# A change to a kernel

A Trainium2 kernel in Tile. Each change is traced through the code before it is run; then its result is given, and at the end why.

## The inputs

From the reference program:

~~~python
D_MODEL = 1024
BATCH = 1
SEQ = 1024
DEPTH = 1
DEC_BATCH = 8
DEC_SEQ = 1
PAST_LEN = 8192
PAGE_SIZE = 128
BRANCH_W = D_MODEL // 2
N_BRANCH = 3
CONV_W = 3
CONV_GROUPS = 8
CHUNK = 128
SGU_HEADS = 8
SGU_HEAD_DIM = BRANCH_W // SGU_HEADS
POOL_WINDOWS = (2, 4, 8, 16)
POOL_GROUPS = len(POOL_WINDOWS)
POOL_GROUP_DIM = BRANCH_W // POOL_GROUPS
POOL_BUF = max(POOL_WINDOWS) - 1
EPS = 1e-6
IN_SIZES = (BRANCH_W, BRANCH_W, BRANCH_W, BRANCH_W,
            BRANCH_W, BRANCH_W, BRANCH_W,
            BRANCH_W, BRANCH_W,
            D_MODEL, D_MODEL, D_MODEL)
IN_COLS = sum(IN_SIZES)
IN_SPLITS = [int(s) for s in np.cumsum(IN_SIZES)[:-1]]
kernel_name = 'hybrid_conv_sgu_pool_decoder_step'
_first_inputs = setup_inputs
_narrow_inputs = setup_inputs
~~~

The reference program's inputs, by name, type and shape:

~~~text
x_prompt: float32 [1, 1024, 1024]
x_sample: float32 [8, 1, 1024]
c_prompt: float32 [1, 1024]
c_sample: float32 [8, 1024]
state_conv: float32 [1, 8, 2, 512]
state_pool: float32 [1, 8, 15, 512]
w_ada: float32 [1, 1024, 3072]
b_ada: float32 [1, 3072]
norm_g: float32 [1, 1024]
w_in: float32 [1, 1024, 7680]
conv_w: float32 [1, 3, 512]
conv_b: float32 [1, 512]
lnv_g: float32 [1, 512]
lnv_b: float32 [1, 512]
sgu_w: float32 [1, 8, 128, 128]
sgu_b: float32 [1, 8, 128]
pool_w: float32 [1, 4, 128, 128]
pool_b: float32 [1, 512]
pool_scale: float32 [1, 512]
w_branch: float32 [1, 3, 512, 1024]
w_out: float32 [1, 1024, 1024]
final_g: float32 [1024]
~~~

## The kernel

This version passes the check below. Parts that the changes do not touch are left out, as marked.

~~~python
from contextlib import ExitStack
import numpy as np
import concourse.bass as bass
import concourse.tile as tile
from concourse import mybir
from concourse._compat import with_exitstack
from concourse.masks import make_identity
F32 = mybir.dt.float32
F32R = mybir.dt.float32r
AF = mybir.ActivationFunctionType
ALU = mybir.AluOpType
AX = mybir.AxisListType
P = 128
D = 1024
W = 512
SEQ = 1024
NS = 8
T = SEQ + NS
CN = 344
NC = T // CN
KD = D // P
KW = W // P
NH = 8
# ... lines 24 to 35 stand in the diff
@with_exitstack
def hybrid_step_kernel(ctx: ExitStack, tc: tile.TileContext, ins, outs):
    nc = tc.nc
    ctx.enter_context(tc.manual_schedule())
    cp = ctx.enter_context(tc.tile_pool(name="const", bufs=1))
# ... lines 41 to 50 stand in the diff
    def split(src, hi, lo):
        A_.activation(hi, src, AF.Copy)
        V.tensor_tensor(lo, src, f32(hi), ALU.subtract)
# ... lines 54 to 57 left out
    def chunk(c):
        return slice(c * CN, (c + 1) * CN)
# ... lines 60 to 64 left out
    final_g = pk[:, 104:112]
# ... lines 66 to 73 left out
    invc = cp.tile([P, 16], F32, name="invc")
# ... lines 75 to 84 left out
    Ac = cp.tile([P, KD, 9], F32, name="Ac")
    Sc = cp.tile([P, KD, 9], F32, name="Sc")
    gt = cp.tile([P, KD, 9], F32, name="gt")
    hs = cp.tile([P, KD, 32], F32, name="hs")
    G_.memset(hs, 0.0)
# ... lines 90 to 102 stand in the diff
        t = [S3(f"ada{k}_{h}", 4, 256) for h in range(2)]
        for h in range(2):
            Q.dma_start(t[h], ins["ada"][k, :, 4 * h : 4 * h + 4, :])
        return t
    def load_w1(k):
        t = S(f"w1r{k}", NG1 * P)
# ... lines 109 to 115 stand in the diff
            if k == KD - 1:
                V.tensor_tensor(sq, xk[k], xk[k], ALU.mult)
            else:
                A_.activation(sq, xk[k], AF.Square)
            if k % 2:
                V.tensor_tensor(sq, sq, prev, ALU.add)
                row_sums(ps, sq, n, nb, k == 1, k == KD - 1)
                warm_up(2 if k < 5 else 0)
# ... lines 124 to 130 stand in the diff
        if c == 1:
            A_.activation(sq, xk[k], AF.Square)
        else:
# ... lines 134 to 153 left out
    def spread(name, dg, n, nb):
        bs = n // nb
        ps = PS(f"sp{name}")
# ... lines 157 to 194 stand in the diff
        n = len(ks)
        for i in range(n + 2):
            if i < n:
# ... lines 198 to 202 left out
    def ada_mm(k, t):
        ps = PS(f"pada{k}")
        for r in range(2):
            for g in range(4):
                kk = 4 * r + g
# ... lines 208 to 212 left out
    def ada_tr(k, sb, ps):
# ... lines 214 to 216 left out
        V.tensor_reduce(s, ps.rearrange("p (h g j) -> p h j g", h=2, g=4)[:, :, 0:9, :],
                        axis=AX.X, op=ALU.add)
# ... lines 219 to 227 left out
    def warm_up(n):
        ps = PS("warm") if n else None
        for i in range(n):
# ... lines 231 to 236 stand in the diff
    w1r[1] = load_w1(1)
    ss0 = sum_squares(x0)
    dg0 = rstd(0, ss0)
# ... lines 240 to 247 left out
    acc1 = [PS(f"g1_{m}") for m in range(NG1)]
# ... lines 249 to 252 left out
    slots = [(k, m) for k in range(2, KD) for m in (0, 2, 4)]
    for i in range(KD):
        at(*slots[i + 1], lambda i=i: add_square(1, i, xs[1], acc_q))
        at(5, 3, lambda i=i: add_square(2, i, xs[2], acc_q))
# ... lines 257 to 260 left out
    def mm3(o, k, f, cols, start, stop):
        PE.matmul(o, lhsT=w1hi[k][:, f], rhs=hhi[k][:, cols], start=start, stop=False)
        PE.matmul(o, lhsT=w1hi[k][:, f], rhs=hlo[k][:, cols], start=False, stop=False)
        PE.matmul(o, lhsT=w1lo[k][:, f], rhs=hhi[k][:, cols], start=False, stop=stop)
    for k in range(KD):
# ... lines 266 to 272 left out
        for m in range(NG1):
# ... lines 274 to 279 left out
                build_h(0, [k + 1])
            if m == NG1 // 2:
                if k + 2 < KD:
# ... lines 283 to 295 stand in the diff
                return
            st["raw"] = S(f"{name}r", parts * kk * P)
            Q.dma_start(st["raw"], src)
        def spl():
            if "hi" in st:
                return
            st["hi"] = S(f"{name}h", parts * kk * P, F32R)
            st["lo"] = S(f"{name}l", parts * kk * P, F32R)
            split(st["raw"], st["hi"], st["lo"])
        def mm():
            rhi, rlo = rhs()
            ps = [PS(f"{name}{idx}p{c}") for c in range(NC)]
            for k in range(kk):
# ... lines 309 to 311 left out
                for c in range(NC):
                    PE.matmul(ps[c][:, :CN], lhsT=st["hi"][:, f], rhs=rlo[k][:, chunk(c)], start=False, stop=False)
                for c in range(NC):
# ... lines 315 to 321 stand in the diff
        wjob(name, ins["win"][n_w[0]], 1, KD, h_ops, post)
        n_w[0] += 1
# ... lines 324 to 338 stand in the diff
            A_.activation(sgb[m - KW][:, c0 : c0 + n], ps[:, :n], AF.Silu)
# ... lines 340 to 346 stand in the diff
                if m0 == 2:
                    xs["d2"] = rstd(2, acc_q[2])
                if m0 == 4:
# ... lines 350 to 353 left out
            for k in range(KD):
                for m in (m0, m0 + 1):
                    f = slice(m * P, (m + 1) * P)
                    mm3(st[m][:, :n], k, f, slice(c0, c0 + n), k == 0, k == KD - 1)
# ... lines 358 to 372 stand in the diff
    def bv_dma():
        bv["raw"] = []
        for i in range(4):
            t = S3(f"bvr{i}", 2, W)
# ... lines 377 to 385 stand in the diff
        Q.dma_start(bv["g"][:, 0, :], ins["lnv_g"].partition_broadcast(P))
        Q.dma_start(bv["g"][:, 1, :], ins["lnv_b"].partition_broadcast(P))
        bv["ws"] = S3("ws", NH, P)
        Q.dma_start(bv["ws"], ins["wsT"])
        G_.affine_select(out=bv["ws"], in_=bv["ws"], pattern=[[0, NH], [1, P]], compare_op=ALU.is_ge,
                         fill=0.0, base=0, channel_multiplier=-1)
        bv["bias"] = S3("sgub", 4, P)
        bv["w00"] = cp.tile([P, 4], F32, name="w00")
        for e in range(2):
            rows = slice(64 * e, 64 * e + 64)
            Q.dma_start(bv["bias"][rows], ins["sgu_b"].rearrange("(g e) t -> e g t", e=2)[e].partition_broadcast(64))
# ... lines 397 to 403 stand in the diff
                whi, wlo = bv["hi"][k // 2][:, k % 2, :], bv["lo"][k // 2][:, k % 2, :]
                lh, ll = hhi[k][:, cols], hlo[k][:, cols]
                PE.matmul(ps, lhsT=lh, rhs=whi, start=k == 0, stop=False)
                PE.matmul(ps, lhsT=lh, rhs=wlo, start=False, stop=False)
                PE.matmul(ps, lhsT=ll, rhs=whi, start=False, stop=k == KD - 1)
        def post():
            if i % 2 == 0:
                bv["v", i // 2] = S3(f"v{i // 2}", 2, W)
            v_stat(i, bv["v", i // 2][:, i % 2, :], st["ps"], P)
            if i in (3, 7):
# ... lines 414 to 423 stand in the diff
        V.bn_stats(b6[:n], v)
        V.bn_aggr(vstat[:n, i, :], b6[:n])
    def v_rsqrt(i0, m, n):
# ... lines 427 to 432 left out
    def v_norm(i, v, rs, n):
        V.tensor_scalar(v, v, vstat[:n, i, 0:1], rs, ALU.subtract, ALU.mult)
        V.tensor_tensor(v, v, bv["g"][:n, 0, :], ALU.mult)
        V.tensor_tensor(v, v, bv["g"][:n, 1, :], ALU.add)
    def v_norm_t(i):
# ... lines 438 to 445 stand in the diff
            for g in range(4):
                kk = 4 * r + g
                PE.matmul(ps[32 * g : 32 * g + 32, :], lhsT=hs[:, kk, :], rhs=bv["raw"][kk // 2][:, kk % 2, :],
# ... lines 449 to 452 left out
    def bvs_sum():
        bv["ps"] = PS("bvs2")
        PE.matmul(bv["ps"][:NS], lhsT=sel, rhs=bv["vp"], start=True, stop=True)
    def bvs_post():
        bv["vs"] = S("vs", W)[:NS]
# ... lines 458 to 464 stand in the diff
            for hf in range(2):
                ps = st[hf] = PS(f"mix{g}_{hf}")
                for c in range(4):
                    ch = 4 * hf + c
                    for e in range(2):
                        v = bv["v", ch // 2][:, ch % 2, g * P + 64 * e : g * P + 64 * e + 64]
                        PE.matmul(ps[64 * e : 64 * e + 64, c * P : (c + 1) * P], lhsT=v,
                                  rhs=bv["ws"][:, 2 * g + e, :], start=True, stop=True)
            st["s"] = PS(f"vsT{g}")
            PE.transpose(st["s"][:, :NS], bv["vs"][:, g * P : (g + 1) * P], ident[:NS, :NS])
        def post():
            for hf in range(2):
# ... lines 477 to 491 stand in the diff
    cnew_p = cp.tile([P, 4, 2], F32, name="cnew_p")
    cnew_s = cp.tile([P, 4, NS, 2], F32, name="cnew_s")
    pnew_p = cp.tile([P, 4, 15], F32, name="pnew_p")
    pnew_s = cp.tile([P, 4, NS, 15], F32, name="pnew_s")
    conv_w = lambda j, t: pk2[:, 3 * j + t : 3 * j + t + 1]
    conv_b = pk2[:, 12:16]
    pool_b = pk2[:, 16:20]
    pool_s = pk2[:, 20:24]
    def small_dma():
        Q.dma_start(pk2, ins["pk2"])
        Q.dma_start(stc, ins["stc"])
# ... lines 503 to 594 stand in the diff
                    a = acc[m] = S(f"acc{m}", T)
                    for c in range(NC):
                        V.tensor_tensor(a[:, chunk(c)], ps[c], s[:, chunk(c)], ALU.mult)
                else:
                    for c in range(NC):
                        V.tensor_tensor(s[:, chunk(c)], ps[c], s[:, chunk(c)], ALU.mult)
# ... lines 601 to 612 stand in the diff
            st["raw"] = [S3(f"gr{b}_{i}", 2, 512) for i in range(4)]
            for i in range(4):
                Q.dma_start(st["raw"][i], ins["ada_g"][:, 2 * i : 2 * i + 2, 512 * b : 512 * b + 512])
        def mm():
            ps = PS(f"pg{b}")
            for r in range(2):
                for g in range(4):
                    kk = 4 * r + g
                    PE.matmul(ps[32 * g : 32 * g + 32, :], lhsT=sc[:, kk, :], rhs=st["raw"][kk // 2][:, kk % 2, :],
                              start=r == 0, stop=r == 1)
            st["p"] = S(f"gp{b}", 512)
            A_.activation(st["p"], ps, AF.Copy)
            st["raw"] = None
        def mm2():
            ps = PS(f"pgt{b}")
            for i in range(4):
                PE.transpose(ps[:, i * P : (i + 1) * P], st["p"][:, i * P : (i + 1) * P], ident)
            s = sm.tile([P, 4, 9], F32, tag="gs", name=f"gs{b}")
# ... lines 631 to 673 stand in the diff
            st["raw"] = S(f"wor{k}", D)
            Q.dma_start(st["raw"], ins["wo"][k])
        def spl():
            wo_h[k] = S(f"woh{k}", D, F32R)
            wo_l[k] = S(f"wol{k}", D, F32R)
            split(st.pop("raw"), wo_h[k], wo_l[k])
            if k == 1:
                split_first(EARLY)
        def mm():
            if k + EARLY + 1 < KD:
                split_first(k + EARLY + 1)
# ... lines 685 to 731 stand in the diff
                ssq[c] = ssq[c], sq
    def o_norm(c):
        c0, n, nb = OC[c]
        ps = PS(f"ss_o{c}")
        row_sums(ps, ssq[c][0], n, nb, True, False)
        row_sums(ps, ssq[c][1], n, nb, False, True)
        ssq[c] = rsqrt_mean(f"o{c}", ps, n, nb)
    def o_out(c):
# ... lines 740 to 769 stand in the diff
            if f == 3:
                o_out(c - 1)
    o_norm(len(OC) - 1)
    o_out(len(OC) - 1)
def kernel(x_prompt, x_sample, c_prompt, c_sample, state_conv, state_pool, w_ada, b_ada, norm_g, w_in, conv_w,
# ... lines 775 to 779 left out
    state_conv, state_pool, w_ada, b_ada, norm_g, w_in, conv_w, conv_b, lnv_g, lnv_b = (
# ... lines 781 to 783 left out
    final_g = np.asarray(final_g)
    xp, xs = x_prompt[0], x_sample[:, 0]
    def cols(v):
        return v.reshape(-1, P).T
# ... lines 788 to 794 left out
    t = {n: tiles(off[n], 4) for n in ("ab", "ac", "ah", "ag", "bg", "cx", "cg")}
# ... lines 796 to 832 left out
    ins = {n[3:]: nc.dram_tensor(n, a.shape, mybir.dt.from_np(a.dtype), kind="ExternalInput").ap()
           for n, a in arrays.items()}
    outs = {n: nc.dram_tensor(f"out_{n}", s, F32, kind="ExternalOutput").ap() for n, s in shapes.items()}
# ... lines 836 to 850 left out
~~~

## The check

Each version is built for the chip and then run in the instruction-level simulator with its race detector on. The run must end, and the outputs must be finite and agree with the reference within bounds. A version can fail by a data race, a semaphore race, a deadlock, NaN or inf, wrong values, a read of memory that it has not written, or a refusal by the build. The simulator fills memory that was never written with NaN and refuses most reads of bytes that still belong to an earlier tile. Tile gives a tile its slot at its first write; tiles of one tag take their slots in the order in which the code first writes them, while other ready work may be reordered; a deadlock over slots is found when the kernel is built.

## Change 1, to the kernel above

~~~diff
--- before.py
+++ after.py
@@ -24,12 +24,15 @@
 EPS = 1e-6
 SLOT = 1040
 NSLOT = 47
-LOOKDMA = 3
-LOOKSPLIT = 2
 NG1 = 6
 EARLY = 2
-GC = ((0, 416, 4), (416, 360, 4), (776, 256, 2))
-OC = ((0, 388, 4), (644, 388, 4), (388, 256, 2))
+HP, HS = SEQ // 2, NS // 2
+H = HP + HS
+HC = H // 2
+GC = ((0, 416, 4), (416, 356, 4), (772, 252, 2), (SEQ, NS, 1))
+QC = ((0, 416, 4, None), (416, 360, 4, 96), (776, 256, 2, 252))
+OC = ((128, 388, 4), (644, 388, 4), (0, 256, 2))
+OE = 128
 WIN = (2, 4, 8, 16)
 def f32(ap):
     return ap.bitcast(F32)
@@ -41,10 +44,19 @@
     sp = ctx.enter_context(tc.tile_pool(name="slots", bufs=NSLOT))
     sm = ctx.enter_context(tc.tile_pool(name="small", bufs=2))
     pp = ctx.enter_context(tc.tile_pool(name="psum", bufs=8, space=bass.MemoryType.PSUM))
+    dp = ctx.enter_context(tc.tile_pool(name="spill", bufs=1, space=bass.MemoryType.DRAM))
     def S(name, cols=SLOT, dt=F32, rows=P):
         return sp.tile([rows, cols], dt, tag="T", name=name)
     def S3(name, a, b, dt=F32):
         return sp.tile([P, a, b], dt, tag="T", name=name)
+    def DR(name):
+        return dp.tile([P, T], F32, tag=name, name=name)
+    def halves(ap):
+        return ap.rearrange("p (h t) -> p h t", h=2)
+    def samples(ap):
+        return halves(ap)[:, :, HP:H]
+    def by_half(ap):
+        return ap.rearrange("p (h t) -> p h t", h=2)
     def PS(name):
         return pp.tile([P, 512], F32, tag="ps", name=name)
     V, A_, G_, PE, Q = nc.vector, nc.scalar, nc.gpsimd, nc.tensor, nc.sync
@@ -90,13 +102,21 @@
     hhi = [S(f"hhi{k}", T, F32R) for k in range(KD)]
     hlo = [S(f"hlo{k}", T, F32R) for k in range(KD)]
     xs, rs_ = {}, {}
+    xsm = cp.tile([P, KD, NS], F32, name="xsm")
     def load_x(c, k0=0, k1=KD):
-        n = GC[c][1]
+        n, at_ = QC[c][1], QC[c][3]
         xk = xs.setdefault(c, {})
         for k in range(k0, k1, SLOT // n):
             q = min(SLOT // n, k1 - k)
             t = S3(f"x{c}_{k}", q, n)
-            Q.dma_start(t, ins[f"xT{c}"][:, k : k + q, :])
+            src = ins[f"xT{c}"][:, k : k + q, :]
+            if at_ is None:
+                Q.dma_start(t, src)
+            else:
+                Q.dma_start(t[:, :, 0:at_], src[:, :, 0:at_])
+                if at_ + HS < n:
+                    Q.dma_start(t[:, :, at_ + HS : n], src[:, :, at_ : n - HS])
+                G_.tensor_copy(t[:, :, at_ : at_ + HS], xsm[:, k : k + q, HS * (c - 1) : HS * c])
             xk |= {k + i: t[:, i, :] for i in range(q)}
         return xk
     def load_ada(k):
@@ -109,7 +129,7 @@
         Q.dma_start(t, ins["w1"][k])
         return t
     def sum_squares(xk):
-        n, nb = GC[0][1:]
+        n, nb = QC[0][1:3]
         ps = PS("ss0")
         for k in range(KD):
             sq = S(f"sq0_{k}", n)
@@ -124,7 +144,7 @@
             prev = sq
         return ps
     def add_square(c, k, xk, acc):
-        n = GC[c][1]
+        n = QC[c][1]
         if k == 0:
             acc[c] = S(f"sqa{c}", n)
         sq = sm.tile([P, 512], F32, tag="sq", name=f"sq{c}_{k}")[:, :n] if k else acc[c]
@@ -157,38 +177,40 @@
         PE.matmul(ps[:, :n], lhsT=ones[:bs, :], rhs=dg[:bs, :n], start=True, stop=True)
         return ps[:, :n]
     def rstd(c, src):
-        n, nb = GC[c][1:]
+        n, nb = QC[c][1:3]
         if c:
             ps = PS(f"ss{c}")
             row_sums(ps, src, n, nb, True, True)
             src = ps
         return rsqrt_mean(f"x{c}", src, n, nb)
     def rstd_all(c, dg):
-        n, nb = GC[c][1:]
+        n, nb = QC[c][1:3]
         ps = spread(f"x{c}", dg, n, nb)
         r = S(f"rB{c}", n)
         A_.activation(r, ps, AF.Copy)
         return r
     def h_norm(c, k):
-        m = GC[c][1]
+        m = QC[c][1]
         th = S(f"th{c}_{k}", 2 * m)
         V.tensor_tensor(th[:, :m], xs[c][k], rs_[c], ALU.mult)
         return th
     def h_mod(c, k, th):
-        c0, m, _ = GC[c]
+        c0, m, _, at_ = QC[c]
         t, h = th[:, :m], th[:, m:]
-        n = m if c < NC - 1 else m - NS
         if c == 0:
-            V.tensor_scalar(h[:, :n], t[:, :n], Ac[:, k, 0:1], Sc[:, k, 0:1], ALU.mult, ALU.add)
+            V.tensor_scalar(h, t, Ac[:, k, 0:1], Sc[:, k, 0:1], ALU.mult, ALU.add)
         else:
-            A_.activation(h[:, :n], t[:, :n], AF.Identity, scale=Ac[:, k, 0:1], bias=Sc[:, k, 0:1])
-        if n < m:
-            V.tensor_tensor(h[:, n:], t[:, n:], Ac[:, k, 1:9], ALU.mult)
-            V.tensor_tensor(h[:, n:], h[:, n:], Sc[:, k, 1:9], ALU.add)
-            V.tensor_copy(hs[:, k, 0:NS], h[:, n:])
+            for a, b in ((0, at_), (at_ + HS, m)):
+                if a < b:
+                    A_.activation(h[:, a:b], t[:, a:b], AF.Identity, scale=Ac[:, k, 0:1], bias=Sc[:, k, 0:1])
+            s = slice(at_, at_ + HS)
+            j = HS * (c - 1)
+            V.tensor_tensor(h[:, s], t[:, s], Ac[:, k, 1 + j : 1 + j + HS], ALU.mult)
+            V.tensor_tensor(h[:, s], h[:, s], Sc[:, k, 1 + j : 1 + j + HS], ALU.add)
+            V.tensor_copy(hs[:, k, j : j + HS], h[:, s])
         A_.activation(hhi[k][:, c0 : c0 + m], h, AF.Copy)
     def h_lo(c, k, th):
-        c0, m, _ = GC[c]
+        c0, m = QC[c][:2]
         V.tensor_tensor(hlo[k][:, c0 : c0 + m], th[:, m:], f32(hhi[k][:, c0 : c0 + m]), ALU.subtract)
     def build_h(c, ks):
         th = {}
@@ -231,6 +253,7 @@
             PE.matmul(ps[:, :P], lhsT=ones, rhs=ones, start=True, stop=True)
     warm_up(13)
     x0 = load_x(0)
+    Q.dma_start(xsm, ins["xT3"])
     ada = {0: load_ada(0)}
     w1r = {0: load_w1(0)}
     ada[1] = load_ada(1)
@@ -283,13 +306,23 @@
                     sb[k + 2] = ada_mm(k + 2, ada.pop(k + 2))
             for f_ in todo.get((k, m), ()):
                 f_()
-            mm3(acc1[m][:, : GC[0][1]], k, f, slice(0, GC[0][1]), k == 0, k == KD - 1)
+            mm3(acc1[m][:, : QC[0][1]], k, f, slice(0, QC[0][1]), k == 0, k == KD - 1)
     jobs = []
+    behind = []
     class Job:
-        def __init__(self, dma=None, split=None, mm=None, post=None):
+        def __init__(self, dma=None, split=None, mm=None, post=None, dur=0.0, ahead=(34.0, 23.0)):
             self.dma, self.split, self.mm, self.post = dma, split, mm, post
+            self.dur, self.ahead = dur, ahead
             jobs.append(self)
-    def wjob(name, src, parts, kk, rhs, post, share=None, idx=0):
+    def later(cost, f):
+        behind.append((cost, f))
+    def do_behind(us=None):
+        while behind and (us is None or us > 0):
+            cost, f = behind.pop(0)
+            f()
+            if us is not None:
+                us -= cost
+    def wjob(name, src, parts, kk, rhs, post, share=None, idx=0, ahead=(34.0, 23.0)):
         st = share if share is not None else {}
         def dma():
             if "raw" in st:
@@ -315,7 +348,7 @@
                     PE.matmul(ps[c][:, :CN], lhsT=st["lo"][:, f], rhs=rhi[k][:, chunk(c)], start=False,
                               stop=k == kk - 1)
             st["ps", idx] = [p[:, :CN] for p in ps]
-        Job(dma, spl, mm, lambda: post(st["ps", idx]))
+        Job(dma, spl, mm, lambda: post(st["ps", idx]), dur=kk * NC * 3 * 0.157, ahead=ahead)
     h_ops = lambda: (hhi, hlo)
     n_w = [0]
     def win_job(name, post):
@@ -324,15 +357,132 @@
     def evac(dst, ps, func):
         for c in range(NC):
             A_.activation(dst[:, chunk(c)], ps[c], func)
+    y_d = {(br, j): DR(f"yd{br}_{j}") for br in range(3) for j in range(KW)}
+    sig_d = {(br, m): DR(f"sd{br}_{m}") for br in range(3) for m in range(KD)}
     def finish_y(y, br, j):
-        yhi[br, j] = S(f"yh{br}_{j}", T, F32R)
-        ylo[br, j] = S(f"yl{br}_{j}", T, F32R)
-        split(y, yhi[br, j], ylo[br, j])
-    yhi, ylo = {}, {}
+        Q.dma_start(y_d[br, j], y)
+    tt = {}
+    def t_sums(k):
+        a, b = S(f"ha{k}", T), S(f"hb{k}", T)
+        G_.tensor_tensor(a, f32(hhi[k]), f32(hlo[k]), ALU.add)
+        G_.tensor_tensor(b, f32(hhi[k + 4]), f32(hlo[k + 4]), ALU.add)
+        if k % 2 == 0:
+            tt["f", k // 2] = S3(f"t1f{k}", 2, H)
+        t1 = tt["f", k // 2][:, k % 2, :]
+        V.tensor_tensor(t1, a[:, H:], a[:, :H], ALU.subtract)
+        t3 = b[:, H:]
+        V.tensor_tensor(t3, b[:, H:], a[:, H:], ALU.subtract)
+        t2 = a[:, :H]
+        V.tensor_tensor(t2, t3, a[:, :H], ALU.add)
+        t4 = b[:, :H]
+        V.tensor_tensor(t4, b[:, :H], t2, ALU.subtract)
+        return t3, t2, t4
+    def t_split(n, k, t):
+        o = tt[n, k] = S3(f"t{n}_{k}", 2, H, F32R)
+        split(t, o[:, 0, :], o[:, 1, :])
+    def t_jobs(k):
+        st = {}
+        later(3.0, lambda: st.update(t=t_sums(k)))
+        for i, n in enumerate((3, 2, 4)):
+            later(0.7, lambda i=i, n=n: t_split(n, k, st["t"][i]))
+    def t1_split():
+        for k in range(KW):
+            split(tt["f", k // 2][:, k % 2, :], hhi[k][:, H:], hlo[k][:, H:])
+        del tt["f", 0], tt["f", 1]
+    def b_block(n, k, cols):
+        if n in ("B11", "T1"):
+            c = slice(cols.start + H * (n == "T1"), cols.stop + H * (n == "T1"))
+            return hhi[k][:, c], hlo[k][:, c]
+        if n in ("B21", "B22"):
+            c = slice(cols.start + H * (n == "B22"), cols.stop + H * (n == "B22"))
+            return hhi[k + KW][:, c], hlo[k + KW][:, c]
+        return tt[n, k][:, 0, cols], tt[n, k][:, 1, cols]
+    def pair_jobs(name, n1, n2, post, o1=None, after=None):
+        st = {}
+        cs = [slice(i * HC, (i + 1) * HC) for i in range(2)]
+        def dma():
+            for x, n in (("a", n1), ("b", n2)):
+                st[x] = S(f"{name}{x}", KD * P)
+                Q.dma_start(st[x], ins["win"][n])
+        def spl(i, src):
+            def f():
+                a, b = st["a"], st["b"]
+                if i == 1:
+                    s = st["s"] = S3(f"{name}s", 2, W)
+                    V.tensor_tensor(s[:, 0, :], b[:, :W], b[:, W:], ALU.add)
+                    V.tensor_tensor(s[:, 1, :], s[:, 0, :], a[:, :W], ALU.subtract)
+                if i == 4:
+                    V.tensor_tensor(b[:, :W], a[:, :W], b[:, :W], ALU.subtract)
+                if i == 5:
+                    V.tensor_tensor(a[:, W:], a[:, W:], st["s"][:, 1, :], ALU.subtract)
+                w = st["w", i] = S3(f"{name}w{i}", 2, W, F32R)
+                split(src(), w[:, 0, :], w[:, 1, :])
+            return f
+        def mm(i, bank, blk, start, stop):
+            def f():
+                w = st["w", i]
+                for s in range(2):
+                    if start:
+                        st[bank, s] = PS(f"{name}{bank}{s}")
+                    o = st[bank, s][:, :HC]
+                    for k in range(KW):
+                        bh, bl = b_block(blk, k, cs[s])
+                        f_ = slice(k * P, (k + 1) * P)
+                        PE.matmul(o, lhsT=w[:, 0, f_], rhs=bh, start=start and k == 0, stop=False,
+                                  skip_group_check=True)
+                        PE.matmul(o, lhsT=w[:, 0, f_], rhs=bl, start=False, stop=False, skip_group_check=True)
+                        PE.matmul(o, lhsT=w[:, 1, f_], rhs=bh, start=False, stop=stop and k == KW - 1,
+                                  skip_group_check=True)
+                del st["w", i]
+            return f
+        def snap(bank, to):
+            def f():
+                st[to] = S(f"{name}{to}", H)
+                for s in range(2):
+                    A_.activation(st[to][:, cs[s]], st[bank, s][:, :HC], AF.Copy)
+            return f
+        def first(half, bank, other):
+            def f():
+                if "O1" not in st and o1 is None:
+                    st["O1"] = S(f"{name}o1", T)
+                for s in range(2):
+                    ps, x = st[bank, s][:, :HC], st[other][:, cs[s]]
+                    if o1 is None:
+                        V.tensor_tensor(st["O1"][:, half * H + s * HC : half * H + (s + 1) * HC], ps, x, ALU.add)
+                    else:
+                        o1(half, s, ps, x)
+                    del st[bank, s]
+                del st[other]
+            return f
+        def second():
+            st["O2"] = S(f"{name}o2", T)
+            for s in range(2):
+                V.tensor_tensor(st["O2"][:, H + s * HC : H + (s + 1) * HC], st["B1", s][:, :HC], st["p5"][:, cs[s]],
+                                ALU.add)
+            del st["p5"]
+        def last():
+            post(st.pop("O1", None), st.pop("O2"), [st.pop(("B1", s))[:, :HC] for s in range(2)])
+            st.clear()
+        a = lambda h: (lambda: st["a"][:, h * W : (h + 1) * W])
+        b = lambda h: (lambda: st["b"][:, h * W : (h + 1) * W])
+        sm_ = lambda h: (lambda: st["s"][:, h, :])
+        steps = (
+            (a(0), "B1", "B11", True, False, snap("B1", "p1")),
+            (sm_(0), "B5", "T1", True, False, snap("B5", "p5")),
+            (sm_(1), "B1", 2, False, False, snap("B1", "u2")),
+            (a(1), "B2", "B21", True, True, first(0, "B2", "p1")),
+            (b(0), "B1", 3, False, False, second),
+            (a(1), "B5", "B22", False, True, first(1, "B5", "u2")),
+            (b(1), "B1", 4, False, True, last),
+        )
+        for i, (src, bank, blk, start, stop, do) in enumerate(steps):
+            Job(dma if i == 0 else None, spl(i, src), mm(i, bank, blk, start, stop), do, dur=2.85, ahead=(24.0, 6.0))
+            if after and i in after:
+                after[i]()
     u = [S(f"u{j}", T) for j in range(KW)]
     sgb = [S(f"sgb{j}", T) for j in range(NG1 - KW)]
     def g1_post(c, m, ps):
-        c0, n, _ = GC[c]
+        c0, n = QC[c][:2]
         if m < KW:
             A_.activation(u[m][:, c0 : c0 + n], ps[:, :n], AF.Gelu_apprx_tanh)
         else:
@@ -340,7 +490,7 @@
     for m in range(NG1):
         g1_post(0, m, acc1[m])
     def g1_job(c, m0):
-        c0, n, _ = GC[c]
+        c0, n = QC[c][:2]
         st = {}
         def mm():
             if c == 1:
@@ -358,15 +508,16 @@
         def post():
             for m in (m0, m0 + 1):
                 g1_post(c, m, st[m])
-        Job(mm=mm, post=post)
+            if c == 2 and m0 == 4:
+                for j in range(NG1 - KW):
+                    later(1.3, lambda j=j: gate_u(j))
+        Job(mm=mm, post=post, dur=7.9 if c == 1 else 5.7)
+    def gate_u(j):
+        V.tensor_tensor(u[j], u[j], sgb[j], ALU.mult)
+        sgb[j] = None
     for c in (1, 2):
         for m0 in range(0, NG1, 2):
             g1_job(c, m0)
-    for j in range(NG1 - KW, KW):
-        def post_bg(ps, j=j):
-            sgb.append(S(f"sgb{j}", T))
-            evac(sgb[j], ps, AF.Silu)
-        win_job(f"bg{j}", post_bg)
     bv = {}
     NV = SEQ // P
     vstat = cp.tile([P, NV + 1, 2], F32, name="vstat")
@@ -377,9 +528,10 @@
             Q.dma_start(t, ins["wbv"][:, 2 * i : 2 * i + 2, :])
             bv["raw"].append(t)
     def bv_split():
-        bv["hi"] = [S3(f"bvh{i}", 2, W, F32R) for i in range(4)]
-        bv["lo"] = [S3(f"bvl{i}", 2, W, F32R) for i in range(4)]
+        bv["hi"], bv["lo"] = [], []
         for i in range(4):
+            bv["hi"].append(S3(f"bvh{i}", 2, W, F32R))
+            bv["lo"].append(S3(f"bvl{i}", 2, W, F32R))
             split(bv["raw"][i], bv["hi"][i], bv["lo"][i])
     def bv_dma2():
         bv["g"] = S3("lnv", 2, W)
@@ -397,7 +549,8 @@
             Q.dma_start(bv["w00"][rows], ins["w00"][e].partition_broadcast(64))
     def bv_job(i):
         st = {}
-        cols = slice(i * P, (i + 1) * P)
+        c0 = i * P + HS * (i >= NV // 2)
+        cols = slice(c0, c0 + P)
         def mm():
             ps = st["ps"] = PS(f"bv{i}")
             for k in range(KD):
@@ -414,10 +567,7 @@
                 bv["rs", i // 4] = v_rsqrt(i - 3, 4, P)
             if i >= 4:
                 v_norm_t(i - 4)
-        if i == 0:
-            Job(bv_dma, bv_split, mm, post)
-        else:
-            Job({1: bv_dma2, 2: lambda: small_dma()}.get(i), None, mm, post)
+        Job({0: bv_dma2, 2: lambda: small_dma()}.get(i), None, mm, post, dur=5.6)
     def v_stat(i, v, ps, n):
         A_.activation(v, ps, AF.Gelu_apprx_tanh)
         b6 = sm.tile([P, 6], F32, tag="bn", name=f"bn{i}")
@@ -438,8 +588,6 @@
         v_norm(i, bv["v", i // 2][:, i % 2, :], bv["rs", i // 4][:, i % 4 : i % 4 + 1], P)
         if i == NV - 1:
             Q.dma_start(outs["v_p"], bv["v", 3][:, 1, :])
-    for i in range(NV):
-        bv_job(i)
     def bvs_mm():
         ps = PS("bvs")
         for r in range(2):
@@ -458,7 +606,6 @@
         v_stat(NV, bv["vs"], bv["ps"][:NS], NS)
         v_norm(NV, bv["vs"], v_rsqrt(NV, 1, NS), NS)
         Q.dma_start(outs["v_s"], bv["vs"])
-    Job(mm=bvs_mm, post=lambda: (v_norm_t(4), v_norm_t(5)))
     def sgu_job(g):
         st = {}
         def mm():
@@ -477,15 +624,24 @@
                 m = S(f"mixb{g}_{hf}", 512)
                 V.tensor_tensor(m.rearrange("p (c t) -> p c t", c=4), st[hf].rearrange("p (c t) -> p c t", c=4),
                                 bv["bias"][:, g : g + 1, :].to_broadcast([P, 4, P]), ALU.add)
-                cols = slice(512 * hf, 512 * hf + 512)
+                cols = slice(H * hf, H * hf + HP)
                 V.tensor_tensor(u[g][:, cols], u[g][:, cols], m, ALU.mult)
             m = sm.tile([P, NS], F32, tag="mixs", name=f"mixs{g}")
             V.tensor_scalar(m, st["s"][:, :NS], bv["w00"][:, g : g + 1], bv["bias"][:, g, 0:1], ALU.mult, ALU.add)
-            V.tensor_tensor(u[g][:, SEQ:T], u[g][:, SEQ:T], m, ALU.mult)
-            V.tensor_tensor(u[g], u[g], sgb[g], ALU.mult)
-            finish_y(u[g], 1, g)
-            u[g] = sgb[g] = None
-        Job(None, None, mm, post)
+            V.tensor_tensor(samples(u[g]), samples(u[g]), by_half(m), ALU.mult)
+            if g < NG1 - KW:
+                finish_y(u[g], 1, g)
+                u[g] = None
+        Job(None, None, mm, post, dur=1.9)
+    def bg_job(j):
+        def post(ps):
+            sgb.append(S(f"sgb{j}", T))
+            evac(sgb[j], ps, AF.Silu)
+        win_job(f"bg{j}", post)
+    def y_b(j):
+        gate_u(j)
+        finish_y(u[j], 1, j)
+        u[j] = None
     pk2 = cp.tile([P, 24], F32, name="pk2")
     stc = cp.tile([P, 4, NS, 2], F32, name="stc")
     stp = cp.tile([P, 4, NS, 15], F32, name="stp")
@@ -503,92 +659,149 @@
         Q.dma_start(stp, ins["stp"])
         V.tensor_copy(cnew_s[:, :, :, 0], stc[:, :, :, 1])
         V.tensor_copy(pnew_s[:, :, :, 0:14], stp[:, :, :, 1:15])
-    def a_jobs(j):
+    def a_pairs(j, n):
         st = {}
-        def post_c(ps):
-            st["ac"] = S(f"ac{j}", T)
-            evac(st["ac"], ps, AF.Copy)
-        def post_h(ps):
-            z = S(f"z{j}", T)
-            for c in range(NC):
-                V.tensor_tensor(z[:, chunk(c)], ps[c], st["ac"][:, chunk(c)], ALU.mult)
-            V.tensor_copy(cnew_p[:, j, :], z[:, SEQ - 2 : SEQ])
-            V.tensor_copy(cnew_s[:, j, :, 1], z[:, SEQ:T])
-            cv = st["cv"] = S(f"cv{j}", T)
-            V.tensor_scalar(cv, z, conv_w(j, 2), conv_b[:, j : j + 1], ALU.mult, ALU.add)
-            for t, s in ((1, 1), (0, 2)):
-                V.scalar_tensor_tensor(cv[:, s:SEQ], z[:, 0 : SEQ - s], conv_w(j, t), cv[:, s:SEQ], ALU.mult, ALU.add)
-                V.scalar_tensor_tensor(cv[:, SEQ:T], stc[:, j, :, t], conv_w(j, t), cv[:, SEQ:T], ALU.mult, ALU.add)
-        def post_b(ps):
-            cv = st["cv"]
-            for c in range(NC):
-                V.tensor_tensor(cv[:, chunk(c)], ps[c], cv[:, chunk(c)], ALU.mult)
-        def post_g(ps):
-            sg = S(f"sga{j}", T)
-            evac(sg, ps, AF.Silu)
-            cv = st.pop("cv")
-            V.tensor_tensor(cv, cv, sg, ALU.mult)
-            finish_y(cv, 0, j)
-            if j == KW - 1:
-                Q.dma_start(outs["conv_p"], cnew_p)
-                Q.dma_start(outs["conv_s"], cnew_s)
-        return [(f"ac{j}", post_c), (f"ah{j}", post_h), (f"ab{j}", post_b), (f"ag{j}", post_g)]
-    def c_jobs(g):
+        def post_z(ac, ah, ps):
+            z = ac
+            for i in range(2):
+                c = slice(i * HC, (i + 1) * HC)
+                V.tensor_tensor(z[:, c], ps[i], ac[:, c], ALU.mult)
+            later(0.7, lambda: V.tensor_tensor(z[:, H:], ah[:, H:], z[:, H:], ALU.mult))
+            def keep():
+                V.tensor_copy(cnew_p[:, j, :], z[:, H + HP - 2 : H + HP])
+                V.tensor_copy(cnew_s[:, j, :, 1].rearrange("p (h t) -> p h t", h=2), samples(z))
+                st["cv"] = S(f"cv{j}", T)
+                V.tensor_scalar(st["cv"], z, conv_w(j, 2), conv_b[:, j : j + 1], ALU.mult, ALU.add)
+            def tap(t, s):
+                cv = st["cv"]
+                zh, ch = halves(z), halves(cv)
+                V.scalar_tensor_tensor(ch[:, :, s:HP], zh[:, :, 0 : HP - s], conv_w(j, t), ch[:, :, s:HP], ALU.mult,
+                                       ALU.add)
+                V.scalar_tensor_tensor(cv[:, H : H + s], z[:, HP - s : HP], conv_w(j, t), cv[:, H : H + s], ALU.mult,
+                                       ALU.add)
+                V.scalar_tensor_tensor(samples(cv), by_half(stc[:, j, :, t]), conv_w(j, t), samples(cv), ALU.mult,
+                                       ALU.add)
+            later(1.1, keep)
+            later(1.5, lambda: tap(1, 1))
+            later(1.5, lambda: tap(0, 2))
+        def post_g(ab, ag, ps):
+            for i in range(2):
+                A_.activation(ag[:, i * HC : (i + 1) * HC], ps[i], AF.Silu)
+            A_.activation(ag[:, H:], ag[:, H:], AF.Silu)
+            def gate():
+                V.tensor_tensor(ab, ab, st.pop("cv"), ALU.mult)
+            def keep():
+                V.tensor_tensor(ab, ab, ag, ALU.mult)
+                finish_y(ab, 0, j)
+                if j == KW - 1:
+                    Q.dma_start(outs["conv_p"], cnew_p)
+                    Q.dma_start(outs["conv_s"], cnew_s)
+            later(1.3, gate)
+            later(1.3, keep)
+        return ((f"az{j}", n, n + 1, post_z), (f"ag{j}", n + 2, n + 3, post_g))
+    def c_pair(g, n):
         st = {}
         w = WIN[g]
-        def post_x(ps):
-            xc = S(f"xc{g}")
-            G_.memset(xc[:, 0:16], 0.0)
-            xs_ = sm.tile([P, NS], F32, tag="xs", name=f"xs{g}")
-            for c in range(NC):
-                n = CN if c < NC - 1 else CN - NS
-                A_.activation(xc[:, 16 + c * CN : 16 + c * CN + n], ps[c][:, :n], AF.Copy)
-            A_.activation(xs_, ps[NC - 1][:, CN - NS : CN], AF.Copy)
-            V.tensor_copy(pnew_p[:, g, :], xc[:, 16 + SEQ - 15 : 16 + SEQ])
-            V.tensor_copy(pnew_s[:, g, :, 14], xs_)
-            s, sh = xc, 1
-            while sh < w:
+        def o1(half, s, ps, x):
+            if "xc" not in st:
+                st["xc"] = S(f"xc{g}")
+                G_.memset(st["xc"][:, 0:16], 0.0)
+                st["xs"] = sm.tile([P, NS], F32, tag="xs", name=f"xs{g}")
+            m = HC - HS * s
+            c0 = 16 + HP * half + HC * s
+            V.tensor_tensor(st["xc"][:, c0 : c0 + m], ps[:, :m], x[:, :m], ALU.add)
+            if s:
+                V.tensor_tensor(st["xs"][:, HS * half : HS * half + HS], ps[:, m:], x[:, m:], ALU.add)
+        def post(_, cg, ps):
+            for i in range(2):
+                A_.activation(cg[:, i * HC : (i + 1) * HC], ps[i], AF.Silu)
+            A_.activation(cg[:, H:], cg[:, H:], AF.Silu)
+            st["sg"] = cg
+            xc, xs_ = st["xc"], st["xs"]
+            box = {"s": xc, "sh": 1}
+            def keep():
+                V.tensor_copy(pnew_p[:, g, :], xc[:, 16 + SEQ - 15 : 16 + SEQ])
+                V.tensor_copy(pnew_s[:, g, :, 14], xs_)
+            def double():
+                s, sh = box["s"], box["sh"]
                 n = S(f"s{g}_{sh}")
                 lo = 2 * sh - 1
                 V.tensor_tensor(n[:, lo:SLOT], s[:, lo:SLOT], s[:, lo - sh : SLOT - sh], ALU.add)
-                s, sh = n, 2 * sh
-            pm = S(f"pm{g}", T)
-            V.scalar_tensor_tensor(pm[:, 0:SEQ], s[:, 16:SLOT], 1.0 / w, xc[:, 16:SLOT], ALU.mult, ALU.subtract)
-            V.tensor_tensor(pm[:, 0 : w - 1], s[:, 16 : 15 + w], invc[:, 0 : w - 1], ALU.mult)
-            V.tensor_tensor(pm[:, 0 : w - 1], pm[:, 0 : w - 1], xc[:, 16 : 15 + w], ALU.subtract)
-            rd = sm.tile([P, NS], F32, tag="rd", name=f"rd{g}")
-            V.tensor_reduce(rd, stp[:, g, :, 16 - w : 15], axis=AX.X, op=ALU.add)
-            V.tensor_tensor(rd, rd, xs_, ALU.add)
-            V.scalar_tensor_tensor(pm[:, SEQ:T], rd, 1.0 / w, xs_, ALU.mult, ALU.subtract)
-            st["hi"] = S(f"pmh{g}", T, F32R)
-            st["lo"] = S(f"pml{g}", T, F32R)
-            split(pm, st["hi"], st["lo"])
-        def post_g(ps):
-            st["sg"] = S(f"sgc{g}", T)
-            evac(st["sg"], ps, AF.Silu)
+                box["s"], box["sh"] = n, 2 * sh
+            def mean():
+                s = box.pop("s")
+                pm = st["pm"] = S(f"pm{g}", T)
+                V.scalar_tensor_tensor(halves(pm)[:, :, 0:HP], by_half(s[:, 16:SLOT]), 1.0 / w, by_half(xc[:, 16:SLOT]),
+                                       ALU.mult, ALU.subtract)
+                V.tensor_tensor(pm[:, 0 : w - 1], s[:, 16 : 15 + w], invc[:, 0 : w - 1], ALU.mult)
+                V.tensor_tensor(pm[:, 0 : w - 1], pm[:, 0 : w - 1], xc[:, 16 : 15 + w], ALU.subtract)
+            def mean_s():
+                rd = sm.tile([P, NS], F32, tag="rd", name=f"rd{g}")
+                V.tensor_reduce(rd, stp[:, g, :, 16 - w : 15], axis=AX.X, op=ALU.add)
+                V.tensor_tensor(rd, rd, xs_, ALU.add)
+                V.scalar_tensor_tensor(samples(st["pm"]), by_half(rd), 1.0 / w, by_half(xs_), ALU.mult, ALU.subtract)
+                st.pop("xc")
+            def split_pm():
+                st["hi"] = S(f"pmh{g}", T, F32R)
+                st["lo"] = S(f"pml{g}", T, F32R)
+                split(st.pop("pm"), st["hi"], st["lo"])
+            later(0.3, keep)
+            for _ in range(g + 1):
+                later(1.3, double)
+            later(1.5, mean)
+            later(0.5, mean_s)
+            later(1.3, split_pm)
         def post_p(ps):
             y = S(f"yc{g}", T)
             for c in range(NC):
                 V.tensor_scalar(y[:, chunk(c)], ps[c], pool_b[:, g : g + 1], pool_s[:, g : g + 1], ALU.add, ALU.mult)
-            V.tensor_tensor(y, y, st["sg"], ALU.mult)
-            finish_y(y, 2, g)
-            if g == KW - 1:
-                Q.dma_start(outs["pool_p"], pnew_p)
-                Q.dma_start(outs["pool_s"], pnew_s)
-        return post_x, post_g, post_p, (lambda: ([st["hi"]], [st["lo"]]))
+            def keep():
+                V.tensor_tensor(y, y, st.pop("sg"), ALU.mult)
+                finish_y(y, 2, g)
+                if g == KW - 1:
+                    Q.dma_start(outs["pool_p"], pnew_p)
+                    Q.dma_start(outs["pool_s"], pnew_s)
+            later(1.3, keep)
+        def rhs():
+            while "hi" not in st:
+                behind.pop(0)[1]()
+            return [st["hi"]], [st["lo"]]
+        return (f"cx{g}", n, n + 1, post, o1), post_p, rhs
     acc = {}
     mhi, mlo = {}, {}
     def split_merged(m):
         mhi[m] = S(f"mh{m}", T, F32R)
         mlo[m] = S(f"ml{m}", T, F32R)
         split(acc.pop(m), mhi[m], mlo[m])
+    def gate_pair(br, i, n):
+        def post(g0, g1, ps):
+            for c in range(2):
+                A_.activation(g1[:, c * HC : (c + 1) * HC], ps[c], AF.Sigmoid)
+            A_.activation(g1[:, H:], g1[:, H:], AF.Sigmoid)
+            A_.activation(g0, g0, AF.Sigmoid)
+            Q.dma_start(sig_d[br, 2 * i], g0)
+            Q.dma_start(sig_d[br, 2 * i + 1], g1)
+        return f"g{br}_{i}", n, n + 1, post
+    yhi, ylo = {}, {}
     def merge_jobs(n, br):
         share = {}
+        ys = {}
+        def y_dma():
+            do_behind()
+            for j in range(KW):
+                ys[j] = S(f"yr{br}_{j}", T)
+                Q.dma_start(ys[j], y_d[br, j])
+        def y_split():
+            for j in range(KW):
+                yhi[br, j] = S(f"yh{br}_{j}", T, F32R)
+                ylo[br, j] = S(f"yl{br}_{j}", T, F32R)
+                split(ys.pop(j), yhi[br, j], ylo[br, j])
+        Job(y_dma, y_split, ahead=(20.0, 8.0))
         for m in range(KD):
             st = {}
-            def post_s(ps, st=st, m=m):
+            def s_dma(st=st, m=m):
                 st["s"] = S(f"sig{br}_{m}", T)
-                evac(st["s"], ps, AF.Sigmoid)
+                Q.dma_start(st["s"], sig_d[br, m])
             def post_p(ps, st=st, m=m):
                 s = st.pop("s")
                 if n == 0:
@@ -601,12 +814,12 @@
                     V.tensor_tensor(acc[m], acc[m], s, ALU.add)
                 if n == 2 and m < EARLY:
                     split_merged(m)
-            win_job(f"g{br}_{m}", post_s)
             if m % 2 == 0:
                 share = {}
+            Job(s_dma, ahead=(11.0, 0.0))
             wjob(f"p{br}_{m // 2}", ins["wbr"][br, m // 2], 2, KW,
                  lambda: ([yhi[br, j] for j in range(KW)], [ylo[br, j] for j in range(KW)]),
-                 post_p, share, m % 2)
+                 post_p, share, m % 2, ahead=(14.0, 9.0))
     def gate_job(b):
         st = {}
         def dma():
@@ -631,43 +844,68 @@
             V.tensor_reduce(s, ps.rearrange("p (f g j) -> p f j g", f=4, g=4)[:, :, 0:9, :], axis=AX.X, op=ALU.add)
             bg = b_ada[:, 16 + 4 * b : 20 + 4 * b].rearrange("p (f o) -> p f o", o=1)
             V.tensor_tensor(gt[:, 4 * b : 4 * b + 4, :], s, bg.to_broadcast([P, 4, 9]), ALU.add)
-        return (lambda: Job(dma=dma, mm=mm)), (lambda: Job(mm=mm2))
-    late = [lambda: Job(mm=bvs_sum, post=lambda: (v_norm_t(6), v_norm_t(7), bvs_post()))]
-    late += [lambda: None] + [(lambda g=g: sgu_job(g)) for g in range(KW)]
-    for b in range(2):
-        late += list(gate_job(b))
+        Job(dma=dma, mm=mm, dur=2.0, ahead=(12.0, 0.0))
+        return lambda: Job(mm=mm2, dur=0.5)
+    Job(bv_dma, bv_split, bvs_mm, dur=2.0, ahead=(30.0, 14.0))
+    for i in range(NV):
+        bv_job(i)
+    jobs[-3].post, p_ = (lambda p=jobs[-3].post: (p(), t_jobs(0))), None
+    bg_job(NG1 - KW)
+    jobs[-1].post = lambda p=jobs[-1].post: (v_norm_t(4), v_norm_t(5), v_norm_t(6), v_norm_t(7), p(), t_jobs(1))
+    Job(mm=bvs_sum, post=bvs_post, dur=1.0)
+    bg_job(NG1 - KW + 1)
+    jobs[-1].post = lambda p=jobs[-1].post: (p(), t_jobs(2), t_jobs(3))
+    for g in range(KW):
+        sgu_job(g)
+        if g >= NG1 - KW:
+            jobs[-1].post = lambda p=jobs[-1].post, g=g: (p(), later(1.3, lambda: y_b(g)))
+    Job(mm=lambda: t1_split())
+    n_w[0] = NG1 - KW
+    pairs = []
     for j in range(KW):
-        for name, post in a_jobs(j):
-            win_job(name, post)
-            if late:
-                late.pop(0)()
+        pairs += [(x, None) for x in a_pairs(j, 2 + 4 * j)]
+    cj = [c_pair(g, 34 + 2 * g) for g in range(KW)]
+    gates = [gate_pair(1, i, 18 + 2 * i) for i in range(KW)] + [gate_pair(0, i, 26 + 2 * i) for i in range(KW)]
+    gates += [gate_pair(2, i, 42 + 2 * i) for i in range(KW)]
+    pw = {}
+    for g in range(KW):
+        pairs.append((cj[g][0], None))
+        def pw_job(g=g):
+            wjob("pw", ins["pw"], 4, 1, cj[g][2], cj[g][1], pw, g, ahead=(14.0, 6.0))
+        pairs.append((gates.pop(0), {4: pw_job}))
+    pairs += [(x, None) for x in gates]
+    for args, after in pairs:
+        pair_jobs(*args, after=after)
     merge_jobs(0, 1)
+    g2 = [gate_job(0)]
+    g2.append(gate_job(1))
     merge_jobs(1, 0)
-    pw = {}
-    cj = [c_jobs(g) for g in range(4)]
-    for g in range(4):
-        win_job(f"cx{g}", cj[g][0])
-        win_job(f"cg{g}", cj[g][1])
-        wjob("pw", ins["pw"], 4, 1, cj[g][3], cj[g][2], pw, g)
+    for f in g2:
+        f()
     merge_jobs(2, 2)
     wo_h, wo_l, xr, oacc = {}, {}, {}, {}
-    c1 = OC[0][1]
     def split_part(m, cols):
         split(acc[m][:, cols], mhi[m][:, cols], mlo[m][:, cols])
     def split_first(m):
         if m >= EARLY:
             mhi[m] = S(f"mh{m}", T, F32R)
             mlo[m] = S(f"ml{m}", T, F32R)
-            split_part(m, slice(0, c1))
+            split_part(m, slice(0, H))
     def split_rest(m):
         if m >= EARLY:
-            split_part(m, slice(c1, T))
+            split_part(m, slice(H, T))
             del acc[m]
     def o_mm3(o, f, k, cols, start, stop):
         w = slice(f * P, (f + 1) * P)
-        PE.matmul(o, lhsT=wo_h[k][:, w], rhs=mhi[k][:, cols], start=start, stop=False)
-        PE.matmul(o, lhsT=wo_h[k][:, w], rhs=mlo[k][:, cols], start=False, stop=False)
-        PE.matmul(o, lhsT=wo_l[k][:, w], rhs=mhi[k][:, cols], start=False, stop=stop)
+        PE.matmul(o, lhsT=wo_h[k][:, w], rhs=cols(mhi[k]), start=start, stop=False)
+        PE.matmul(o, lhsT=wo_h[k][:, w], rhs=cols(mlo[k]), start=False, stop=False)
+        PE.matmul(o, lhsT=wo_l[k][:, w], rhs=cols(mhi[k]), start=False, stop=stop)
+    def o_cols(c, ap):
+        if c < len(OC) - 1:
+            return ap[:, OC[c][0] : OC[c][0] + OC[c][1]]
+        return halves(ap)[:, :, 0:OE]
+    def o_like(c, ap):
+        return ap if c < len(OC) - 1 else by_half(ap)
     def o_job(k):
         st = {}
         def dma():
@@ -685,47 +923,59 @@
             for f in range(KD):
                 if k == 0:
                     oacc[f] = PS(f"o0_{f}")
-                o_mm3(oacc[f][:, :c1], f, k, slice(0, c1), k == 0, k == KD - 1)
+                o_mm3(oacc[f][:, : OC[0][1]], f, k, lambda x: o_cols(0, x), k == 0, k == KD - 1)
         def post():
             for f in (2 * k - 4, 2 * k - 3):
                 if 0 <= f < KD:
                     xr[f] = S(f"xr{f}", T)
-                    Q.dma_start(xr[f], ins["xf"][f])
+                    Q.dma_start(halves(xr[f])[:, :, 0:HP], by_half(ins["xf"][f, :, 0:SEQ]))
+                    Q.dma_start(samples(xr[f]), by_half(ins["xf"][f, :, SEQ:T]))
             split_rest(k)
-        Job(dma, spl, mm, post)
+        Job(dma, spl, mm, post, dur=4.3, ahead=(16.0, 9.5))
     for k in range(KD):
         o_job(k)
-    def call(i, what):
-        if 0 <= i < len(jobs) and getattr(jobs[i], what):
-            getattr(jobs[i], what)()
-    for i in range(LOOKDMA):
-        call(i, "dma")
-    for i in range(LOOKSPLIT):
-        call(i, "split")
-    for i in range(len(jobs)):
-        call(i + LOOKDMA, "dma")
-        call(i + LOOKSPLIT, "split")
-        call(i, "mm")
-        call(i, "post")
+    at_us = [0.0]
+    for j in jobs:
+        at_us.append(at_us[-1] + j.dur)
+    ahead = {"dma": 0, "split": 0}
+    def run_ahead(i, what, n):
+        while ahead[what] < len(jobs):
+            j = ahead[what]
+            if j > i and at_us[j] - at_us[i] > jobs[j].ahead[n]:
+                return
+            ahead[what] += 1
+            if f := getattr(jobs[j], what):
+                f()
+    for i, job in enumerate(jobs):
+        run_ahead(i, "dma", 0)
+        run_ahead(i, "split", 1)
+        if job.mm:
+            job.mm()
+        do_behind(0.45 * job.dur)
+        if job.post:
+            job.post()
     ssq, yz = {}, {}
     def o_post(c, f, ps):
-        c0, n, _ = OC[c]
-        m = n - NS if c0 + n == T else n
-        x = xr[f][:, c0 : c0 + n]
-        V.scalar_tensor_tensor(x[:, :m], ps[:, :m], gt[:, f, 0:1], x[:, :m], ALU.mult, ALU.add)
-        if m < n:
-            t = sm.tile([P, NS], F32, tag="gx", name=f"gx{f}")
-            V.tensor_tensor(t, ps[:, m:n], gt[:, f, 1:9], ALU.mult)
+        n = OC[c][1]
+        x = o_cols(c, xr[f])
+        ps = o_like(c, ps)
+        if c < len(OC) - 1:
+            m = n - HS
+            V.scalar_tensor_tensor(x[:, :m], ps[:, :m], gt[:, f, 0:1], x[:, :m], ALU.mult, ALU.add)
+            t = sm.tile([P, HS], F32, tag="gx", name=f"gx{f}")
+            V.tensor_tensor(t, ps[:, m:n], gt[:, f, 1 + HS * c : 1 + HS * c + HS], ALU.mult)
             V.tensor_tensor(x[:, m:], x[:, m:], t, ALU.add)
+        else:
+            V.scalar_tensor_tensor(x, ps, gt[:, f, 0:1], x, ALU.mult, ALU.add)
         if c == len(OC) - 1 and f in (4, 5):
             yz[f] = S(f"yz{f}", n)
-            G_.tensor_scalar(yz[f], x, final_g[:, f : f + 1], None, ALU.mult)
-        sq = sm.tile([P, 512], F32, tag="sq", name=f"osq{c}_{f}")[:, :n]
+            G_.tensor_scalar(o_like(c, yz[f]), x, final_g[:, f : f + 1], None, ALU.mult)
         if f == 0:
             ssq[c] = S(f"ssq{c}", n)
-            A_.activation(ssq[c], x, AF.Square)
+            A_.activation(o_like(c, ssq[c]), x, AF.Square)
         else:
-            A_.activation(sq, x, AF.Square)
+            sq = sm.tile([P, 512], F32, tag="sq", name=f"osq{c}_{f}")[:, :n]
+            A_.activation(o_like(c, sq), x, AF.Square)
             if f < KD - 1:
                 V.tensor_tensor(ssq[c], ssq[c], sq, ALU.add)
             else:
@@ -740,30 +990,35 @@
         c0, n, nb = OC[c]
         r = spread(f"o{c}", ssq.pop(c), n, nb)
         if c < len(OC) - 1:
+            t0 = c0 - HS * c
             for f in range(KD):
-                x = xr[f][:, c0 : c0 + n]
+                x = o_cols(c, xr[f])
                 V.scalar_tensor_tensor(x, x, final_g[:, f : f + 1], r, ALU.mult, ALU.mult)
-                Q.dma_start(outs["y"][f, :, c0 : c0 + n], x)
+                Q.dma_start(outs["y"][f, :, t0 : t0 + n - HS], x[:, : n - HS])
+                Q.dma_start(outs["y"][f, :, SEQ + HS * c : SEQ + HS * c + HS], x[:, n - HS :])
             return
         rc = S("rc", n)
         A_.activation(rc, r, AF.Copy)
         for f0 in (0, 2, 4, 6):
             yo = S3(f"yo{f0}", 2, n)
             for f in range(f0, f0 + 2):
+                y = yo[:, f - f0, :]
                 if f in yz:
-                    G_.tensor_tensor(yo[:, f - f0, :], yz[f], rc, ALU.mult)
+                    G_.tensor_tensor(y, yz[f], rc, ALU.mult)
                 else:
-                    V.scalar_tensor_tensor(yo[:, f - f0, :], xr[f][:, c0 : c0 + n], final_g[:, f : f + 1], rc, ALU.mult,
+                    V.scalar_tensor_tensor(by_half(y), o_cols(c, xr[f]), final_g[:, f : f + 1], by_half(rc), ALU.mult,
                                            ALU.mult)
-            Q.dma_start(outs["y"][f0 : f0 + 2, :, c0 : c0 + n].rearrange("f p t -> p f t"), yo)
+            for h in range(2):
+                Q.dma_start(outs["y"][f0 : f0 + 2, :, HP * h : HP * h + OE].rearrange("f p t -> p f t"),
+                            yo[:, :, OE * h : OE * h + OE])
     for f in range(KD):
         o_post(0, f, oacc.pop(f))
     for c in range(1, len(OC)):
-        c0, n, _ = OC[c]
+        n = OC[c][1]
         for f in range(KD):
             ps = PS(f"o{c}_{f}")[:, :n]
             for k in range(KD):
-                o_mm3(ps, f, k, slice(c0, c0 + n), k == 0, k == KD - 1)
+                o_mm3(o_like(c, ps), f, k, lambda x, c=c: o_cols(c, x), k == 0, k == KD - 1)
             o_post(c, f, ps)
             if f == 2:
                 o_norm(c - 1)
~~~

### Trace

1. Hunks in order.
 - Constants: LOOKDMA and LOOKSPLIT go. H = 516 and HC = 258 come, with GC/QC/OC re-cut. NSLOT stays 47.
 - A DRAM pool `spill` and the helpers `DR`, `halves`, `samples`.
 - `load_x`: splits DMAs around sample columns filled from `xsm`.
 - h building: QC instead of GC.
 - `Job`: gains `dur` and `ahead`; `later`/`do_behind` queue deferred work.
 - `pair_jobs`: seven-product matrix scheme on banks B1, B5, B2. `t_jobs` forms its operands, and y and sigmoid go through DRAM.
 - bv work moves directly after the g1 jobs; bg work comes later.
 - Merge, output and driver loop: time-based lookahead, halved output columns.

2. Column layout. Prompt columns are 0..511 and 516..1027; samples are 512..515 and 1028..1031. QC[1] starts at 416 with at_ = 96, and 416+96 = 512. QC[2] starts at 776 with at_ = 252, which gives 1028. `t[:, :, 100:360]` takes `src[:, :, 96:356]`, 260 columns on each side. Every column of each x tile has a writer: DMA, or `G_.tensor_copy` from `xsm`. The host lines that build `xT3` are left out.

3. Is the seven-product scheme algebraically right? With B11, B12 the halves of hhi/hlo 0..3 and B21, B22 those of 4..7, `t_sums` gives T1 = B12−B11, t3 = B22−B12, t2 = t3+B11, t4 = B21−t2. Weights: s0 = A21+A22, s1 = s0−A11; step 4 uses A11−A21, step 5 uses A12−s1.
 - B1 gathers P1 (snap p1), then +s1·t2 (snap u2), then +(A11−A21)·t3, then +A22·t4.
 - C11 is B2+p1. C12 is B5 (P5+P3)+u2. C22 is B1+p5 after step 4. C21 is the final B1.
 These are the correct identities.

4. Are weights overwritten too soon? `a[:, W:]` is split at i = 3 and overwritten at i = 5. `b[:, :W]` is overwritten at i = 4, after s was formed at i = 1. `hhi[k][:, H:]` is replaced by T1 in `t1_split`, after the bg jobs, and B12 is not named by any step. The order holds.

5. PSUM. A pair holds at most B1×2, B5×2, B2×2, six of eight banks. In a pair the accumulating groups have a bank each, so one `start` does not clear another group's bits (the Trainium skill, PSUM page: `first_mm` clears a whole bank on the quadrants the matmul writes). No fault seen.

6. Now the driver's lookahead against the slot pool. Jobs 0..2 are g1 c=1 with dur 7.9, and jobs 3..5 are c=2 with 5.7. `at_us` is 0, 7.9, 15.8, 23.7, 29.4, 35.1, 40.8. Job 6 is `Job(bv_dma, bv_split, bvs_mm, dur=2.0, ahead=(30.0, 14.0))` at 40.8. Job 7 is `bv_job(0)` with `bv_dma2` at 42.8, ahead 34. Job 9 carries `small_dma` at 54.0.
 - i = 0: job 5 at 35.1 exceeds 34, return.
 - i = 1: 40.8−7.9 = 32.9 > 30, return.
 - i = 2: 40.8−15.8 = 25.0 ≤ 30, so `bv_dma` is issued. 42.8−15.8 = 27.0 ≤ 34, so `bv_dma2` is issued too. Job 9: 38.2 > 34, return.
 So `run_ahead(2, "dma", 0)` first-writes bvr0..3 (four slots) and lnv, ws, sgub (three slots); w00 is in `cp`. That is seven slots ahead of job 2's own `mm`.

7. What is live when job 2's `mm` begins, in tag "T"?
 - hhi 8 and hlo 8: 16, read long afterwards.
 - w1hi 8 and w1lo 8: 16. `mm3` indexes both per k, 768 columns each; two do not fit in 1040 columns, so one slot apiece. They are read through job 5.
 - u 4 and sgb 2: 6, written by `g1_post(0, m, ...)`.
 - x2: SLOT // 256 = 4, so two tiles.
 - The seven from step 6.
8. Does job 2's `mm` need another slot? It has `if c == 1:`, then `if m0 == 2: xs["d2"] = rstd(2, acc_q[2])` (job 1), then `if m0 == 4:` with four lines left out. Normalized chunk 2 must be built after job 1's `rstd` and before job 3 reads its h columns, and the m0 == 4 branch is the only place for that. The build goes through `rstd_all`, whose `r = S(f"rB{c}", n)` takes a slot, and `h_norm`, whose `th = S(f"th{c}_{k}", 2 * m)` takes another. So rB2 is the 48th tile.

9. Can any of the 47 be released first? x2 tiles are last read by `V.tensor_tensor(th[:, :m], xs[c][k], rs_[c], ALU.mult)`, which needs rB2. w1 needs the jobs 3..5 matmuls, and those read hhi/hlo of chunk 2, built from th2. u and sgb live on to `gate_u` and the sgu jobs. bvr0..3 are last read in `bvs_mm`, job 6, behind all g1 matmuls on PE. lnv, ws and sgub are read later still. Each release waits for rB2, and rB2 waits for a release. Could rB2 be placed before the bv tiles? Tiles of a tag take slots in written order, and `run_ahead` precedes `job.mm()`, so no.

10. Was this covered before? The removed `call(i + LOOKDMA, "dma")` with 3 first reached a DMA job (index 6) at i = 3, after chunk 2 was built, so at i = 2 the seven slots of step 6 were free. The new time-based reach moved seven slots forward.

11. Correction on the next suspicion: `bv_split` at i = 4 (11.4 ≤ 14) also exceeds the pool, with 16+16+6+7 = 45 plus eight new tiles. There, w1 tiles can release as job 5's matmuls run on PE, since jobs 4 and 5 need only four banks and no earlier A_ work of their own. That overfill alone need not cycle.

12. Remaining places. DRAM y and sigmoid are written by `finish_y` and `gate_pair` before the merge reads, and `y_dma` runs `do_behind()` first. Output: OC columns 128..515, 644..1031, then 0..127 with 516..643 cover 1032 columns once. No fault seen.

13. Weighing. The arithmetic and layout hold on the printed lines. The first thing met is slot exhaustion at job 2: 47 held, rB2 and th2 still to be written, every release behind them. The part resting on left-out lines is the exact position of the chunk 2 build and the w1 tile count, both strongly constrained by printed uses. The forecast is a deadlock over slots, found at build.

Verdict before the run: it deadlocks (chance of passing: 30 in 100).

### Result

The version deadlocked.

~~~text
DeadlockException: Deadlock detected!
Tile rB2_980 (needed by I-981, InstActivation from kernel.py::190) is waiting for a slot of tag 'T' of pool 'slots' (bufs=47); all of that tag's slots are held by bvr0_958, bvr1_960, bvr2_962, bvr3_964, hhi0_114, hhi1_115, hhi2_116, hhi3_117, hhi4_118, hhi5_119, hhi6_120, hhi7_121, hlo0_122, hlo1_123, hlo2_124, hlo3_125, hlo4_126, hlo5_127, hlo6_128, hlo7_129, lnv_966, sgb0_824, sgb1_825, sgub_972, u0_820, u1_821, u2_822, u3_823, w1h0_231, w1h1_279, w1h2_337, w1h3_395, w1h4_450, w1h5_509, w1h6_574, w1h7_657, w1l0_248, w1l1_281, w1l2_339, w1l3_397, w1l4_452, w1l5_511, w1l6_576, w1l7_659, ws_969 [cut]
If the tiles on a line above must be live at the same time, raise bufs= for their tag or give some of them another tag.
  line 1091, in kernel: with tile.TileContext(nc) as tc:
~~~

## Trying a fix

Steps 6 to 9 found this fault. `rB2` is the tile left waiting for tag 'T' (bufs=47); the holders named include bvr0..3, lnv, ws and sgub, the seven that `ahead=(30.0, 14.0)` let in at i = 2. The list is cut after 45 names; the last two are likely x2 tiles.

~~~diff
--- before.py
+++ after.py
@@ -847,5 +847,5 @@
         Job(dma=dma, mm=mm, dur=2.0, ahead=(12.0, 0.0))
         return lambda: Job(mm=mm2, dur=0.5)
-    Job(bv_dma, bv_split, bvs_mm, dur=2.0, ahead=(30.0, 14.0))
+    Job(bv_dma, bv_split, bvs_mm, dur=2.0, ahead=(24.0, 14.0))
     for i in range(NV):
         bv_job(i)
~~~

At i = 2 the distance 25.0 now exceeds 24.0, and jobs are taken in order, so `bv_dma2` waits too. At i = 3 both run, with chunk 2 likely built: 38 + 7 = 45 slots. The split at i = 4 overfills the pool, but job 5's matmuls free w1 tiles without it. The risk is a second slot shortage that this one hid, around the sgu jobs and the first pairs, where deferred tiles, v tiles and weights meet. Chance of passing: 69 in 100.

The patched version passed the check.

The run confirms that, with the bv loads one job later, no slot cycle remains and the outputs agree; the patched version was not run on a chip. The patch cures the fault: the code now writes these loads after what job 2's `mm` writes. The rest of the time-based lookahead stays. The pass also bears out the forecast that the overfill by the split need not cycle. The place of the chunk 2 build stands in left-out lines. The failed run had the bv tiles ahead of `rB2`, and the patched one passes with the loads before job 3's `mm`, so both fit a build in job 2. The margin is small: 25.0 against 24.0. `bv_dma2` keeps its default 34.0 and waits only because jobs are taken in order.

## Why change 1 failed

The deciding rule is Tile's: a tile takes its slot at its first write, in written order within a tag, so loads issued by `run_ahead` before `job.mm()` keep their slots ahead of what that job writes. Here every release among the holders lay behind the tile that was waiting. The kernel before the change was protected by its fixed reach of three jobs: at i = 2 it reached only index 5, a g1 job without a load.

On a chip. The build stops while the instructions are being ordered, so no program exists and nothing reaches a chip.

The trace in hindsight. Steps 6 to 9 decided it: the 25.0 and 27.0 distances, seven early tiles, 47 held, `rB2` the next. Step 11 holds as well: the patched version keeps the split lead of 14.0 and passes.

The seven early tiles fill exactly that room.

Steps 8 and 10 inferred the place of the chunk 2 build from left-out lines, and step 7 inferred one slot per w1 tile. The message settles that `rB2` is the waiting tile and that the w1 tiles hold sixteen slots. It does not print the x2 tiles, so that part of step 7 remains likely.

To carry over. When a fixed job lookahead becomes a time-based one, work out at each early job which loads it now issues, and add their tiles to the live ones of that tag before the job's own first write. If the sum fills `bufs`, check whether any holder can be released without the tile that is waiting.
